# Start-up rework of the first normalisation and PE warm-up, plus extra matmuls beside the last output tile

A Trainium2 kernel in Tile, reviewed for correctness before it was run.

## The reference

~~~python
import jax, jax.numpy as jnp
from jax import lax
import numpy as np
D_MODEL = 1024
BATCH = 1
SEQ = 512
DEPTH = 1
CHUNK = 64
LEFT_CHUNKS = 8
BAND = (LEFT_CHUNKS + 1) * CHUNK
N_HEADS = 8
HEAD_DIM = 64
D_ATTN = N_HEADS * HEAD_DIM
REL_CLIP = 128
D_CONV = 512
CONV_WIDTH = 31
N_BRANCH = 2
D_IN = 3 * D_ATTN + 2 * D_CONV + N_BRANCH * D_MODEL
D_FF = 2816
EPS = 1e-6
kernel_name = "hybrid_chunked_attn_conformer_conv_macaron"
def rms_norm(x, g):
    xf = x.astype(jnp.float32)
    y = xf * lax.rsqrt(jnp.mean(xf * xf, axis=-1, keepdims=True) + EPS)
    return (y * g.astype(jnp.float32)).astype(x.dtype)
def layer_norm(x, g, b):
    xf = x.astype(jnp.float32)
    mu = jnp.mean(xf, axis=-1, keepdims=True)
    var = jnp.mean(jnp.square(xf - mu), axis=-1, keepdims=True)
    y = (xf - mu) * lax.rsqrt(var + EPS)
    return (y * g.astype(jnp.float32) + b.astype(jnp.float32)).astype(x.dtype)
def swiglu(x, w_gate, w_up, w_down):
    return (jax.nn.silu(x @ w_gate) * (x @ w_up)) @ w_down
def chunked_attention(q, k, v, rel_table):
    B, S, H, Dh = q.shape
    nc = S // CHUNK
    qc = q.reshape(B, nc, CHUNK, H, Dh)
    pad = ((0, 0), (LEFT_CHUNKS, 0), (0, 0), (0, 0), (0, 0))
    kp = jnp.pad(k.reshape(B, nc, CHUNK, H, Dh), pad)
    vp = jnp.pad(v.reshape(B, nc, CHUNK, H, Dh), pad)
    k_band = jnp.concatenate([kp[:, j:j + nc] for j in range(LEFT_CHUNKS + 1)], axis=2)
    v_band = jnp.concatenate([vp[:, j:j + nc] for j in range(LEFT_CHUNKS + 1)], axis=2)
    scores = jnp.einsum('bnqhd,bnkhd->bnhqk', qc, k_band).astype(jnp.float32) * (HEAD_DIM ** -0.5)
    qi = jnp.arange(CHUNK)[:, None]
    kj = jnp.arange(BAND)[None, :]
    dist = qi + LEFT_CHUNKS * CHUNK - kj
    idx = jnp.clip(dist, -REL_CLIP, REL_CLIP) + REL_CLIP
    bias = rel_table.astype(jnp.float32)[:, idx]
    scores = scores + bias[None, None]
    key_chunk = jnp.arange(nc)[:, None] + (jnp.arange(BAND) // CHUNK)[None, :] - LEFT_CHUNKS
    valid = (key_chunk >= 0)[None, :, None, None, :]
    scores = jnp.where(valid, scores, jnp.float32(-1e30))
    p = jax.nn.softmax(scores, axis=-1).astype(v.dtype)
    out = jnp.einsum('bnhqk,bnkhd->bnqhd', p, v_band)
    return out.reshape(B, S, H * Dh)
def conv_module(c_in, glu_bias, dw_w, dw_b, ln_g, ln_b, w_out):
    c = c_in + glu_bias
    c = c[..., :D_CONV] * jax.nn.sigmoid(c[..., D_CONV:])
    c = lax.conv_general_dilated(
        c, dw_w.astype(c.dtype), window_strides=(1,), padding=((CONV_WIDTH - 1, 0),),
        dimension_numbers=('NWC', 'WIO', 'NWC'), feature_group_count=D_CONV) + dw_b
    c = jax.nn.silu(layer_norm(c, ln_g, ln_b))
    return c @ w_out
def hybrid_mixer(u, w_in, gate_bias, rel_table, w_attn_out, conv_glu_bias, conv_dw_w,
                 conv_dw_b, conv_ln_g, conv_ln_b, conv_w_out, w_out):
    B, S, _ = u.shape
    proj = u @ w_in
    q, k, v, c_in, g = jnp.split(
        proj, [D_ATTN, 2 * D_ATTN, 3 * D_ATTN, 3 * D_ATTN + 2 * D_CONV], axis=-1)
    shp = (B, S, N_HEADS, HEAD_DIM)
    y_a = chunked_attention(q.reshape(shp), k.reshape(shp), v.reshape(shp), rel_table) @ w_attn_out
    y_b = conv_module(c_in, conv_glu_bias, conv_dw_w, conv_dw_b, conv_ln_g, conv_ln_b, conv_w_out)
    gates = jax.nn.sigmoid(g + gate_bias)
    merged = gates[..., :D_MODEL] * y_a + gates[..., D_MODEL:] * y_b
    return merged @ w_out
def setup_inputs(seed: int = 0) -> dict:
    key = jax.random.key(seed)
    ks = jax.random.split(key, 32)
    L, D = DEPTH, D_MODEL
    def w(k, shape, fan_in):
        return jax.random.normal(k, shape, jnp.float32) * (fan_in ** -0.5)
    def gain(k, shape):
        return 1.0 + 0.05 * jax.random.normal(k, shape, jnp.float32)
    def small(k, shape, s=0.02):
        return s * jax.random.normal(k, shape, jnp.float32)
    return {
        "x": jax.random.normal(ks[0], (BATCH, SEQ, D), jnp.float32),
        "ffn1_norm_pre": gain(ks[1], (L, D)),
        "ffn1_w_gate": w(ks[2], (L, D, D_FF), D),
        "ffn1_w_up": w(ks[3], (L, D, D_FF), D),
        "ffn1_w_down": w(ks[4], (L, D_FF, D), D_FF),
        "ffn1_norm_post": gain(ks[5], (L, D)),
        "mix_norm_pre": gain(ks[6], (L, D)),
        "w_in": w(ks[7], (L, D, D_IN), D),
        "gate_bias": small(ks[8], (L, N_BRANCH * D), 0.1),
        "rel_table": small(ks[9], (L, N_HEADS, 2 * REL_CLIP + 1), 0.5),
        "w_attn_out": w(ks[10], (L, D_ATTN, D), D_ATTN),
        "conv_glu_bias": small(ks[11], (L, 2 * D_CONV)),
        "conv_dw_w": w(ks[12], (L, CONV_WIDTH, 1, D_CONV), CONV_WIDTH),
        "conv_dw_b": small(ks[13], (L, D_CONV)),
        "conv_ln_g": gain(ks[14], (L, D_CONV)),
        "conv_ln_b": small(ks[15], (L, D_CONV)),
        "conv_w_out": w(ks[16], (L, D_CONV, D), D_CONV),
        "w_out": w(ks[17], (L, D, D), D),
        "mix_norm_post": gain(ks[18], (L, D)),
        "ffn2_norm_pre": gain(ks[19], (L, D)),
        "ffn2_w_gate": w(ks[20], (L, D, D_FF), D),
        "ffn2_w_up": w(ks[21], (L, D, D_FF), D),
        "ffn2_w_down": w(ks[22], (L, D_FF, D), D_FF),
        "ffn2_norm_post": gain(ks[23], (L, D)),
    }
def reference(x, ffn1_norm_pre, ffn1_w_gate, ffn1_w_up, ffn1_w_down, ffn1_norm_post,
              mix_norm_pre, w_in, gate_bias, rel_table, w_attn_out, conv_glu_bias,
              conv_dw_w, conv_dw_b, conv_ln_g, conv_ln_b, conv_w_out, w_out, mix_norm_post,
              ffn2_norm_pre, ffn2_w_gate, ffn2_w_up, ffn2_w_down, ffn2_norm_post):
    h = x
    for l in range(DEPTH):
        f = swiglu(rms_norm(h, ffn1_norm_pre[l]), ffn1_w_gate[l], ffn1_w_up[l], ffn1_w_down[l])
        h = h + 0.5 * rms_norm(f, ffn1_norm_post[l])
        m = hybrid_mixer(rms_norm(h, mix_norm_pre[l]), w_in[l], gate_bias[l], rel_table[l],
                         w_attn_out[l], conv_glu_bias[l], conv_dw_w[l], conv_dw_b[l],
                         conv_ln_g[l], conv_ln_b[l], conv_w_out[l], w_out[l])
        h = h + rms_norm(m, mix_norm_post[l])
        f = swiglu(rms_norm(h, ffn2_norm_pre[l]), ffn2_w_gate[l], ffn2_w_up[l], ffn2_w_down[l])
        h = h + 0.5 * rms_norm(f, ffn2_norm_post[l])
    return h
_drawn_inputs = setup_inputs
def setup_inputs(seed=0):
    import zlib
    import numpy as np
    out = dict(_drawn_inputs(seed))
    spreads = {}
    factors = {'conv_glu_bias': 3.653, 'conv_ln_b': 4.016, 'ffn2_norm_post': 3.676}
    for name, (base, spread) in spreads.items():
        noise = np.random.default_rng([zlib.crc32(name.encode()), seed]).standard_normal(out[name].shape)
        drawn = base * np.exp(spread * noise) if base else spread * noise
        out[name] = __import__('jax').numpy.asarray(drawn.astype(out[name].dtype))
    for name, factor in factors.items():
        out[name] = (out[name] * factor).astype(out[name].dtype)
    return out
~~~

## The kernel before

This version passed the check below.

~~~python
from contextlib import ExitStack
import concourse.bass as bass
import concourse.tile as tile
from concourse import mybir
from concourse.masks import make_identity
from concourse._compat import with_exitstack
F32 = mybir.dt.float32
F32R = mybir.dt.float32r
BF16 = mybir.dt.bfloat16
AF = mybir.ActivationFunctionType
ALU = mybir.AluOpType
P = 128
S = 512
D = 1024
NT = S // P
KD = D // P
FF = 2816
NF = FF // P
H = 8
DH = 64
DC = 512
NC = DC // P
CW = 31
CLIP = 128
TAB = 2 * CLIP + 1
TABP = 640
EPS = 1e-6
C_GATE = 0
C_GLU = C_GATE + 16
C_DWW = C_GLU + 8
C_DWB = C_DWW + NC * CW
C_LNG = C_DWB + NC
C_LNB = C_LNG + NC
C_ALL = C_LNB + NC
TAIL = 5
AHEAD = 3
HALF = S // 2
CONV_MAIN = 90
CONV_STEP = 8
GATE_ORDER = [(i, j) for j in range(6) for i in range(2)]
@with_exitstack
def kernel_body(
    ctx: ExitStack,
    tc: tile.TileContext,
    x: bass.AP,
    gains: bass.AP,
    chan: bass.AP,
    rel: bass.AP,
    w1: bass.AP,
    wm: bass.AP,
    w2: bass.AP,
    out: bass.AP,
):
    nc = tc.nc
    ctx.enter_context(tc.manual_schedule(engines={mybir.EngineType.Pool}))
    ALLP = slice(None)
    const = ctx.enter_context(tc.tile_pool(name="const", bufs=1))
    gpool = ctx.enter_context(tc.tile_pool(name="gpool", bufs=2))
    raws = ctx.enter_context(tc.tile_pool(name="raws", bufs=3))
    ring = ctx.enter_context(tc.tile_pool(name="ring", bufs=6))
    upool = ctx.enter_context(tc.tile_pool(name="upool", bufs=1))
    tmps = ctx.enter_context(tc.tile_pool(name="tmps", bufs=3))
    stat = ctx.enter_context(tc.tile_pool(name="stat", bufs=8))
    psum = ctx.enter_context(tc.tile_pool(name="psum", bufs=8, space=bass.MemoryType.PSUM))
    dram = ctx.enter_context(tc.tile_pool(name="dram", bufs=1, space=bass.MemoryType.DRAM))
    def bank():
        return psum.tile([P, 512], F32, name="ps")
    def two_banks():
        return [bank(), bank()]
    def wide():
        return tmps.tile([P, D], F32, name="xn")
    def split(hi, lo, src):
        nc.scalar.copy(out=hi, in_=src)
        nc.vector.tensor_tensor(out=lo, in0=src, in1=hi.bitcast(F32), op=ALU.subtract)
    blocks = [w[i] for w in (w1, wm, w2) for i in range(w.shape[0])]
    ready = []
    def prefetch(n):
        while blocks and len(ready) < n:
            raw = raws.tile([P, 1024], F32, name="raw")
            nc.sync.dma_start(out=raw, in_=blocks.pop(0))
            pair = (ring.tile([P, 1024], F32R, name="whi"), ring.tile([P, 1024], F32R, name="wlo"))
            split(pair[0], pair[1], raw)
            ready.append(pair)
    def weight(ahead=AHEAD):
        prefetch(ahead + 1)
        return ready.pop(0)
    def in_order():
        return tc.manual_schedule(engines={mybir.EngineType.PE, mybir.EngineType.DVE, mybir.EngineType.Activation})
    def part(pair, *idx):
        return pair[0][idx], pair[1][idx]
    def mm3(ps, a, b, start, stop):
        nc.tensor.matmul(ps, a[0], b[0], start=start, stop=False)
        nc.tensor.matmul(ps, a[0], b[1], start=False, stop=False)
        nc.tensor.matmul(ps, a[1], b[0], start=False, stop=stop)
    def gain(i):
        g = gpool.tile([P, D], F32, name="gain")
        nc.scalar.dma_start(out=g, in_=gains[i, :].partition_broadcast(P))
        return g
    def sums_of_squares(src, junk, scale):
        src = src if isinstance(src, list) else [src]
        n = D // len(src)
        sums = []
        for i, v in enumerate(src):
            sums.append(stat.tile([P, 1], F32, name="ss"))
            nc.scalar.activation(out=junk[:, i * n:(i + 1) * n], in_=v, func=AF.Square, scale=(scale / D) ** 0.5,
                                 accum_out=sums[i])
        return sums
    def rstd_from(sums, scale):
        ms = stat.tile([P, 1], F32, name="ms")
        if len(sums) > 1:
            nc.vector.scalar_tensor_tensor(ms, sums[0], scale * EPS, sums[1], op0=ALU.add, op1=ALU.add)
        else:
            nc.gpsimd.tensor_scalar(ms, sums[0], scale * EPS, None, op0=ALU.add)
        r = stat.tile([P, 1], F32, name="rstd")
        nc.gpsimd.tensor_tensor(r, ms, mhalf, op=ALU.pow)
        return r
    def norm(t, g, n=1):
        xn = wide()
        parts = [slice(i * D // n, (i + 1) * D // n) for i in range(n)]
        r = rstd_from(sums_of_squares([h[:, t, sl] for sl in parts], xn, 1.0), 1.0)
        for sl in parts:
            nc.vector.scalar_tensor_tensor(xn[:, sl], h[:, t, sl], r, g[:, sl], op0=ALU.mult, op1=ALU.mult)
        return xn
    def turn(t, xn, u):
        ts = slice(t * P, (t + 1) * P)
        pss = two_banks()
        for k in range(KD):
            nc.tensor.transpose(pss[k // 4][:, (k % 4) * P:(k % 4 + 1) * P], xn[:, k * P:(k + 1) * P], ident)
        for b, ps in enumerate(pss):
            ks = slice(4 * b, 4 * b + 4)
            split(u[0][:, ks, ts], u[1][:, ks, ts], ps.rearrange("p (k c) -> p k c", c=P))
    def add_normed(t, y, g, scale):
        tmp = wide()
        r = rstd_from(sums_of_squares(y, tmp, scale), scale)
        for i, v in enumerate(y):
            sl = slice(i * 512, (i + 1) * 512)
            nc.vector.scalar_tensor_tensor(tmp[:, sl], v, r, g[:, sl], op0=ALU.mult, op1=ALU.mult)
            nc.vector.tensor_tensor(out=h[:, t, sl], in0=h[:, t, sl], in1=tmp[:, sl], op=ALU.add)
    def new_u():
        return (upool.tile([P, KD, S], F32R, name="uh"), upool.tile([P, KD, S], F32R, name="ul"))
    def columns(w, u, ps, lo=0, hi=S, ks=range(KD), by_part=False):
        if by_part:
            for i, (wi, ui) in enumerate(((0, 0), (1, 0), (0, 1))):
                for k in ks:
                    nc.tensor.matmul(ps[:, lo:hi], w[wi][:, k * P:(k + 1) * P], u[ui][:, k, lo:hi],
                                     start=i == 0 and k == 0, stop=i == 2 and k == KD - 1)
            return
        for k in ks:
            mm3(ps[:, lo:hi], part(w, ALLP, slice(k * P, (k + 1) * P)),
                part(u, ALLP, k, slice(lo, hi)), k == 0, k == KD - 1)
    def rows(w, act, k, acc, t, start, stop, cols=(0, 1)):
        a = part(act, ALLP, k, slice(t * P, (t + 1) * P))
        for i, (ai, bi) in enumerate(((0, 0), (0, 1), (1, 0))):
            for n in cols:
                nc.tensor.matmul(acc[n], a[ai], w[bi][:, n * 512:(n + 1) * 512],
                                 start=start and i == 0, stop=stop and i == 2)
    def row_product(n, act, post, pre=None, turned=None):
        accs = [two_banks() for _ in range(NT)]
        for k in range(n - TAIL):
            w = weight()
            for t in range(NT):
                rows(w, act, k, accs[t], t, k == 0, False)
        ws = [weight(0) for _ in range(TAIL)]
        prefetch(2)
        def run(t, ks, cols=(0, 1)):
            for k in ks:
                rows(ws[k - n + TAIL], act, k, accs[t], t, k == 0, k == n - 1, cols)
        tail = range(n - TAIL, n)
        with in_order():
            for t in range(NT):
                if t < 2 or not turned:
                    if t == NT - 1:
                        for c in range(2):
                            run(t, tail, (c,))
                    else:
                        run(t, tail)
                else:
                    run(t, tail[:TAIL // 2])
                    turned(t - 2)
                    run(t, tail[TAIL // 2:])
                    pre(t - 1)
                    if t == NT - 1:
                        prefetch(3)
                post(t, accs[t])
                if t == 0 and pre:
                    pre(0)
    ident = const.tile([P, P], F32, name="ident")
    make_identity(nc, ident)
    h = const.tile([P, NT, D], F32, name="h")
    mhalf = const.tile([P, 1], F32, name="mhalf")
    nc.vector.memset(mhalf, -0.5)
    first = stat.tile([P, 1], F32, name="first")
    nc.scalar.activation(out=first, in_=mhalf, func=AF.Silu)
    def load_x(t):
        nc.sync.dma_start(out=h[:, t, :], in_=x[t * P:(t + 1) * P, :])
    row = wide()
    nc.scalar.dma_start(out=row[0:1, :], in_=gains[0:1, :])
    load_x(0)
    load_x(1)
    g_pre = gpool.tile([P, D], F32, name="gain")
    with tc.tile_pool(name="warm", bufs=1) as wp, tc.manual_schedule(engines={mybir.EngineType.PE}):
        ones = wp.tile([P, P], F32, name="ones")
        nc.vector.memset(ones, 1.0)
        wr = wp.tile([P, 512], F32R, name="wr")
        nc.vector.memset(wr.bitcast(F32), 1.0)
        wb = wp.tile([P, 512], BF16, name="wb")
        nc.vector.memset(wb, 1.0)
        warm = bank()
        for _ in range(6):
            nc.tensor.matmul(warm, wr[:, 0:P], wr, start=True, stop=True)
        for b, ps in enumerate(two_banks()):
            sl = slice(b * 512, (b + 1) * 512)
            nc.tensor.matmul(ps, ones[0:1, :], row[0:1, sl], start=True, stop=True)
            nc.scalar.copy(out=g_pre[:, sl], in_=ps)
        for i in range(4):
            nc.tensor.matmul(warm, wr[:, i * P:(i + 1) * P], wr, start=True, stop=True)
        for i in range(8):
            c0 = max(i - 4, 0) * P
            nc.tensor.matmul(warm, wb[:, c0:c0 + P], wb, start=True, stop=True)
    ch = const.tile([P, C_ALL], F32, name="ch")
    tab_d = dram.tile([H, TABP], F32, name="tab_d")
    def ffn(u, steps, post, pre=None, turned=None, between=None):
        with tc.tile_pool(name="ffn_h", bufs=1) as hp:
            ht = (hp.tile([P, NF, S], F32R, name="hth"), hp.tile([P, NF, S], F32R, name="htl"))
            def hidden(j, ps):
                sh = wide()
                nc.scalar.activation(out=sh[:, 0:S], in_=ps[0], func=AF.Silu)
                nc.vector.tensor_tensor(out=sh[:, S:], in0=sh[:, 0:S], in1=ps[1], op=ALU.mult)
                split(ht[0][:, j, :], ht[1][:, j, :], sh[:, S:])
            ws = []
            head = len(steps)
            pss = [two_banks() for _ in range(head // 2)]
            with in_order():
                for lo in (0, HALF):
                    for i in range(head):
                        if lo == 0:
                            for step in steps[i]:
                                step()
                            ws.append(weight(0))
                        columns(ws[i], u, pss[i // 2][i % 2], lo, lo + HALF, by_part=lo == 0)
            for j, ps in enumerate(pss):
                hidden(j, ps)
            if between:
                between()
            for j in range(head // 2, NF):
                ps = two_banks()
                for i in range(2):
                    columns(weight(), u, ps[i])
                hidden(j, ps)
            row_product(NF, ht, post, pre, turned)
    xns = {}
    u1 = new_u()
    def pre1(t):
        xns[t] = norm(t, g_pre)
    def turned0(t):
        turn(t, xns[t], u1)
    with in_order():
        pre1(0)
        pre1(1)
        prefetch(1)
        load_x(2)
        turned0(0)
        turned0(1)
        prefetch(2)
        load_x(3)
        pre1(2)
    umix = []
    later = {}
    def constants():
        later["post"] = gain(1)
        later["mix"] = gain(2)
        nc.scalar.dma_start(out=ch, in_=chan)
        tab = wide()
        nc.scalar.dma_start(out=tab[0:H, 0:TAB], in_=rel)
        nc.vector.tensor_scalar(tab[0:H, 0:TAB], tab[0:H, 0:TAB], -1.0, None, op0=ALU.mult)
        nc.vector.tensor_copy(out=tab[0:H, TAB:TABP], in_=tab[0:H, TAB - 1:TAB].broadcast_to([H, TABP - TAB]))
        nc.scalar.dma_start(out=tab_d, in_=tab[0:H, 0:TABP])
    def post1(t, y):
        add_normed(t, y, later["post"], 4.0)
    def pre_mix(t):
        xns[t] = norm(t, later["mix"], 2)
    def turned1(t):
        if not umix:
            umix.append(new_u())
        turn(t, xns[t], umix[0])
    def do(f, *args):
        return lambda: f(*args)
    ffn(u1, [[], [do(prefetch, 2), do(pre1, 3)], [do(prefetch, 2), do(turned0, 2)], [do(prefetch, 2), do(turned0, 3)]],
        post1, pre_mix, turned1, constants)
    um = umix[0]
    with tc.tile_pool(name="mix", bufs=1) as mix:
        att = (mix.tile([P, NC, S], F32R, name="atth"), mix.tile([P, NC, S], F32R, name="attl"))
        acc = mix.tile([P, NC, S], F32, name="acc")
        cs = {}
        sgs = {}
        pools = {}
        def conv(j):
            for w in range(CW):
                wc = ch[:, C_DWW + j * CW + w:C_DWW + j * CW + w + 1]
                if w == 0:
                    nc.vector.tensor_scalar(acc[:, j, :], cs[j][:, 0:S], wc, ch[:, C_DWB + j:C_DWB + j + 1],
                                            op0=ALU.mult, op1=ALU.add)
                else:
                    nc.vector.scalar_tensor_tensor(acc[:, j, :], cs[j][:, w:w + S], wc, acc[:, j, :],
                                                   op0=ALU.mult, op1=ALU.add)
                yield
        def room_for_gates(j):
            if j < 3:
                return wide()
            if j < 5:
                return gpool.tile([P, D], F32, name="gain")
            if j == 5:
                return mix.tile([P, D], F32, name="sg")
            if j == 6:
                return pools["mixb"].tile([P, D], F32, name="sg6")
            pools["acc"] = mix.tile([P, 2 * D], F32, name="acc")
            return pools["acc"][:, 0:D]
        def gate(i, j, ps):
            if i == 0:
                sgs[j] = room_for_gates(j)
            c0 = C_GATE + 8 * i + j
            nc.scalar.activation(out=sgs[j][:, i * S:(i + 1) * S], in_=ps, func=AF.Identity,
                                 bias=ch[:, c0:c0 + 1])
        def centred():
            cn = []
            for t in range(NT):
                tp = bank()
                for j in range(NC):
                    nc.tensor.transpose(tp[:, j * P:(j + 1) * P], acc[:, j, t * P:(t + 1) * P], ident)
                st = stat.tile([P, 6], F32, name="bst")
                nc.vector.bn_stats(st, tp)
                mv = stat.tile([P, 2], F32, name="bmv")
                nc.vector.bn_aggr(mv, st)
                va = stat.tile([P, 1], F32, name="ms")
                nc.gpsimd.tensor_scalar(va, mv[:, 1:2], EPS, None, op0=ALU.add)
                r = stat.tile([P, 1], F32, name="rstd")
                nc.gpsimd.tensor_tensor(r, va, mhalf, op=ALU.pow)
                cn.append((tp, mv, r))
            for t, (tp, mv, r) in enumerate(cn):
                cn[t] = mix.tile([P, CW - 1 + S], F32, name="c", bufs=NC)
                nc.vector.tensor_scalar(cn[t][:, 0:S], tp, mv[:, 0:1], r, op0=ALU.subtract, op1=ALU.mult)
            return cn
        with tc.tile_pool(name="attn", bufs=1) as ap, tc.tile_pool(name="attn2", bufs=2) as ap2:
            vs = ap.tile([P, NT, H, 2 * DH], F32R, name="vs")
            def glu(j, ps):
                c = cs[j] = mix.tile([P, CW - 1 + S], F32, name="c", bufs=NC)
                nc.vector.memset(c[:, 0:CW - 1], 0.0)
                sb = wide()[:, 0:S]
                c0 = C_GLU + j
                nc.scalar.activation(out=sb, in_=ps[1], func=AF.Sigmoid, bias=ch[:, c0 + NC:c0 + NC + 1])
                nc.vector.scalar_tensor_tensor(c[:, CW - 1:], ps[0], ch[:, c0:c0 + 1], sb,
                                               op0=ALU.add, op1=ALU.mult)
            def values(t, ps):
                for k in range(KD):
                    mm3(ps, part(um, ALLP, k, slice(t * P, (t + 1) * P)),
                        part(wv[k // 2], ALLP, slice((k % 2) * 512, (k % 2 + 1) * 512)), k == 0, k == KD - 1)
                split(vs[:, t, :, 0:DH], vs[:, t, :, DH:], ps.rearrange("p (h d) -> p h d", h=H))
            mix_steps = [[do(prefetch, 5), do(pre_mix, 3)], [], [], [do(turned1, 2), do(prefetch,3)], [], [do(turned1, 3)]]
            with in_order():
                pcs = [two_banks() for _ in range(3)]
                wc = []
                for i in range(6):
                    for step in mix_steps[i]:
                        step()
                    wc.append(weight(0))
                    columns(wc[i], um, pcs[i // 2][i % 2], 0, HALF, by_part=True)
                for i in range(6):
                    columns(wc[i], um, pcs[i // 2][i % 2], HALF, S)
                    prefetch(min(i + 1, 3))
                    if i % 2:
                        glu(i // 2, pcs[i // 2])
            wv = [weight(0) for _ in range(4)]
            for t in range(NT):
                values(t, bank())
            def queries_keys(ps):
                kls = [ap.tile([P, S], F32R, name=f"kl{e}") for e in range(2)]
                qs = [ap.tile([P, S], F32R, name=f"q{e}") for e in range(2)]
                khs = [ap.tile([P, S], F32R, name=f"k{e}") for e in range(2)]
                own = (slice(0, DH), slice(DH, P))
                for rs, q, kh in zip(own, qs, khs):
                    nc.scalar.mul(out=q[rs, :], in_=ps[0][rs, :], mul=-(DH ** -0.5))
                    nc.scalar.copy(out=kh[rs, :], in_=ps[1][rs, :])
                for rs, ro, q, kh, kl in zip(own, own[::-1], qs, khs, kls):
                    nc.vector.scalar_tensor_tensor(q[ro, :], ps[0][rs, :], -(DH ** -0.5), q[rs, :].bitcast(F32),
                                                   op0=ALU.mult, op1=ALU.subtract)
                    nc.vector.tensor_tensor(out=kl[rs, :], in0=ps[1][rs, :], in1=kh[rs, :].bitcast(F32), op=ALU.subtract)
                    nc.scalar.copy(out=kh[ro, :], in_=kh[rs, :].bitcast(F32))
                    nc.scalar.copy(out=kl[ro, :], in_=kl[rs, :].bitcast(F32))
                return list(zip(qs, khs, kls))
            biases = [ap.tile([P, S], F32, name=f"bias{i}") for i in range(2)]
            for t in biases:
                nc.vector.memset(t[0:64, 0:64], 1e30)
            def positions(hd):
                for lo, c0 in ((0, 64), (64, 0)):
                    nc.scalar.dma_start(out=biases[hd % 2][lo:lo + 64, c0:S], in_=bass.AP(
                        tensor=tab_d.tensor, offset=tab_d.offset + hd * TABP + 1 + lo + c0, ap=[[1, 64], [1, S - c0]]))
            def exponents(sc, n, bias):
                s = ap2.tile([P, S], F32, name="s", bufs=4)
                mx = stat.tile([P, 1], F32, name="mx")
                nc.vector.tensor_tensor_reduce(s[:, 0:n], sc, bias[:, 0:n][:, ::-1], 1.0, 3e38,
                                               op0=ALU.add, op1=ALU.min, accum_out=mx)
                sm = stat.tile([P, 1], F32, name="sm")
                nc.scalar.activation(out=s[:, 0:n], in_=s[:, 0:n], func=AF.Exp, bias=mx, scale=-1.0, accum_out=sm)
                return s, sm, n
            def normalize(s, sm, n):
                ri = stat.tile([P, 1], F32, name="ri")
                nc.vector.reciprocal(ri, sm)
                nc.scalar.activation(out=s[:, 0:n], in_=s[:, 0:n], func=AF.Copy, scale=ri)
            def pieces(pick, n):
                ps = [bank() for _ in range(n)]
                for i in range(n):
                    w = weight()
                    for ks in (range(0, KD // 2), range(KD // 2, KD)):
                        columns(w, um, ps[i], ks=ks)
                        yield
                pick(ps)
            got = {}
            def take_qk(ps):
                got["qk"] = queries_keys(ps)
            def stream():
                for i, j in GATE_ORDER:
                    yield from pieces(lambda ps: gate(i, j, ps[0]), 1)
                    if i == 0 and j + 1 < H // 2:
                        yield from pieces(take_qk, 2)
            positions(0)
            fill = stream()
            def scores(hd):
                q, kh, kl = got["qk"][hd % 2]
                ss = []
                if hd + 1 < H:
                    positions(hd + 1)
                for tq in range(NT):
                    sc = bank()
                    n = (tq + 1) * P
                    qs = slice(tq * P, n)
                    nc.tensor.matmul(sc[:, 0:n], q[:, qs], kh[:, 0:n], start=True, stop=False)
                    nc.tensor.matmul(sc[:, 0:n], q[:, qs], kl[:, 0:n], start=False, stop=True)
                    ss.append(exponents(sc[:, 0:n], n, biases[hd % 2]))
                return ss
            def turn_exponents(ss):
                pt = (ap.tile([P, 3, S], F32R, name="pth"), ap.tile([P, 3, S], F32R, name="ptl"))
                for tq in range(NT):
                    tp = bank()
                    for tk in range(tq + 1):
                        nc.tensor.transpose(tp[:, tk * P:(tk + 1) * P], ss[tq][0][:, tk * P:(tk + 1) * P], ident)
                    n = min(tq + 1, 3)
                    qs = slice(tq * P, (tq + 1) * P)
                    split(pt[0][:, 0:n, qs], pt[1][:, 0:n, qs], tp[:, 0:n * P].rearrange("p (k c) -> p k c", c=P))
                    if tq == 3:
                        split(pt[0][:, 1, 0:P], pt[1][:, 1, 0:P], tp[:, 3 * P:])
                    if tq % 2:
                        next(fill)
                return pt
            def weighted(hd, pt):
                rs = slice(hd % 2 * DH, (hd % 2 + 1) * DH)
                po = bank()
                for tk in range(NT):
                    r, c0, c1 = (tk, tk * P, S) if tk < 3 else (1, 0, P)
                    for i, p in enumerate(pt):
                        nc.tensor.matmul(po[:, tk * P:], vs[:, tk, hd, :], p[:, r, c0:c1],
                                         start=tk + i == 0, stop=tk == NT - 1 and i == 1)
                both = ap2.tile([P, S], F32, name="both", bufs=1)
                nc.scalar.copy(out=both[0:DH, :], in_=po[DH:, :])
                nc.vector.tensor_tensor(out=both[rs, :], in0=po[0:DH, :], in1=both[0:DH, :], op=ALU.add)
                split(att[0][rs, hd // 2, :], att[1][rs, hd // 2, :], both[rs, :])
            for _ in pieces(take_qk, 2):
                pass
            last = pieces(lambda ps: glu(NC - 1, ps), 2)
            for _ in range(2):
                next(last)
            ss = scores(0)
            for _ in last:
                pass
            for hd in range(H):
                next(fill)
                for v in ss:
                    normalize(*v)
                next(fill)
                pt = turn_exponents(ss)
                if hd + 1 < H:
                    ss = scores(hd + 1)
                weighted(hd, pt)
            taps = (None for j in range(NC) for _ in conv(j))
            def conv_steps(n):
                for _ in range(n):
                    next(taps, None)
            conv_steps(CONV_MAIN)
            with tc.manual_schedule(engines={mybir.EngineType.DVE}):
                for _ in fill:
                    conv_steps(CONV_STEP)
        with tc.tile_pool(name="mixb", bufs=1) as mb:
            pools["mixb"] = mb
            cv = (mb.tile([P, NC, S], F32R, name="cvh"), mb.tile([P, NC, S], F32R, name="cvl"))
            def swished(cn):
                for j in range(NC):
                    tp = bank()
                    for t in range(NT):
                        nc.tensor.transpose(tp[:, t * P:(t + 1) * P], cn[t][:, j * P:(j + 1) * P], ident)
                    sw = pools["acc"][:, D + (j % 2) * S:D + (j % 2 + 1) * S]
                    nc.scalar.activation(out=sw, in_=tp, func=AF.Silu, scale=ch[:, C_LNG + j:C_LNG + j + 1],
                                         bias=ch[:, C_LNB + j:C_LNB + j + 1])
                    split(cv[0][:, j, :], cv[1][:, j, :], sw)
            m = (mb.tile([P, KD, S], F32R, name="mh"), mb.tile([P, KD, S], F32R, name="ml"))
            def merge(j):
                w = weight()
                sg = sgs[j]
                nc.scalar.activation(out=sg, in_=sg, func=AF.Sigmoid)
                for i, src in enumerate((att, cv)):
                    ps = bank()
                    for k in range(4):
                        c0 = (4 * i + k) * P
                        mm3(ps, part(w, ALLP, slice(c0, c0 + P)), part(src, ALLP, k), k == 0, k == 3)
                    sl = slice(i * S, (i + 1) * S)
                    nc.vector.tensor_tensor(out=sg[:, sl], in0=sg[:, sl], in1=ps, op=ALU.mult)
                nc.vector.tensor_tensor(out=sg[:, 0:S], in0=sg[:, 0:S], in1=sg[:, S:], op=ALU.add)
                split(m[0][:, j, :], m[1][:, j, :], sg[:, 0:S])
            def gate_pieces(j):
                for i in range(2):
                    ps = bank()
                    columns(weight(), um, ps)
                    gate(i, j, ps)
                    yield
            with in_order():
                for _ in gate_pieces(6):
                    conv_steps(CONV_STEP)
                conv_steps(NC * CW)
                cn = centred()
                last = gate_pieces(7)
                next(last)
                swished(cn)
                next(last)
            with tc.manual_schedule(engines={mybir.EngineType.Activation}):
                for j in range(KD):
                    merge(j)
            g_post = gain(3)
            g_pre = gain(4)
            u2 = []
            def post_mix(t, y):
                add_normed(t, y, g_post, 1.0)
            def pre2(t):
                xns[t] = norm(t, g_pre, 2)
            def turned2(t):
                if not u2:
                    u2.append(new_u())
                turn(t, xns[t], u2[0])
            row_product(KD, m, post_mix, pre2, turned2)
    g_last = gain(5)
    def post2(t, y):
        if t < NT - 1:
            add_normed(t, y, g_last, 4.0)
            nc.sync.dma_start(out=out[t * P:(t + 1) * P, :], in_=h[:, t, :])
            return
        tmp = wide()
        halves = [slice(0, D // 2), slice(D // 2, D)]
        sums = sums_of_squares(y, wide(), 4.0)
        nc.vector.tensor_tensor(out=tmp[:, halves[0]], in0=y[0], in1=g_last[:, halves[0]], op=ALU.mult)
        r = rstd_from(sums, 4.0)
        nc.vector.tensor_tensor(out=tmp[:, halves[1]], in0=y[1], in1=g_last[:, halves[1]], op=ALU.mult)
        for i, sl in enumerate(halves):
            nc.vector.scalar_tensor_tensor(tmp[:, sl], tmp[:, sl], r, h[:, t, sl], op0=ALU.mult, op1=ALU.add)
            (nc.sync, nc.scalar)[i].dma_start(out=out[t * P:(t + 1) * P, sl], in_=tmp[:, sl])
    ffn(u2[0], [[do(prefetch, 5), do(pre2, 3)], [], [], [do(turned2, 2), do(prefetch, 3)], [], [do(turned2, 3)]], post2)
def _column_blocks(w):
    import numpy as np
    k, n = w.shape
    return np.ascontiguousarray(w.reshape(k // P, P, n // P, P).transpose(2, 1, 0, 3)).reshape(n // P, P, k)
def _ffn_blocks(gate, up, down):
    import numpy as np
    gu = np.stack([_column_blocks(gate), _column_blocks(up)], axis=1)
    return np.concatenate([gu.reshape(-1, P, D), down.reshape(NF, P, D)])
def _mixer_blocks(w_in, w_attn_out, conv_w_out, w_out):
    import numpy as np
    q, k, v = w_in[:, 0:512], w_in[:, 512:1024], w_in[:, 1024:1536]
    a, b, g = w_in[:, 1536:2048], w_in[:, 2048:2560], w_in[:, 2560:]
    vb = v.reshape(4, 2, P, 512).transpose(0, 2, 1, 3).reshape(4, P, 1024)
    cb = np.stack([_column_blocks(a), _column_blocks(b)], axis=1).reshape(-1, P, D)
    qk = np.stack([_column_blocks(q), _column_blocks(k)], axis=1)
    gb = _column_blocks(g)
    yb = np.concatenate([_column_blocks(w_attn_out), _column_blocks(conv_w_out)], axis=2)
    order = [cb[0:6], vb, qk[0], cb[6:8]]
    for i, j in GATE_ORDER:
        order.append(gb[KD * i + j][None])
        if i == 0 and j + 1 < H // 2:
            order.append(qk[j + 1])
    order += [gb[6::KD], gb[7::KD], yb]
    return np.concatenate(order + [w_out.reshape(KD, P, D)])
def kernel(**inputs):
    import numpy as np
    import concourse.bacc as _bacc
    import concourse.tile as _tile
    from concourse import mybir as _mybir
    from concourse.bass_utils import run_bass_kernel_spmd as _run
    a = {n: np.asarray(v) for n, v in inputs.items()}
    one = {n: v[0] for n, v in a.items()}
    def cols(v):
        return v.reshape(-1, P).T
    dw = one["conv_dw_w"].reshape(CW, NC, P).transpose(2, 1, 0).reshape(P, NC * CW)
    chan = np.concatenate([cols(one["gate_bias"]), cols(one["conv_glu_bias"]), dw, cols(one["conv_dw_b"]),
                           cols(one["conv_ln_g"]), cols(one["conv_ln_b"])], axis=1)
    gains = np.stack([one[n] for n in ("ffn1_norm_pre", "ffn1_norm_post", "mix_norm_pre", "mix_norm_post",
                                       "ffn2_norm_pre", "ffn2_norm_post")])
    ins = {
        "x": one["x"],
        "gains": gains,
        "chan": chan,
        "rel": one["rel_table"],
        "w1": _ffn_blocks(one["ffn1_w_gate"], one["ffn1_w_up"], one["ffn1_w_down"]),
        "wm": _mixer_blocks(one["w_in"], one["w_attn_out"], one["conv_w_out"], one["w_out"]),
        "w2": _ffn_blocks(one["ffn2_w_gate"], one["ffn2_w_up"], one["ffn2_w_down"]),
    }
    nc = _bacc.Bacc("TRN2", target_bir_lowering=False, num_devices=1, dynamic_dma_scratch_size=1024)
    arrays, args = {}, []
    for name, v in ins.items():
        v = np.ascontiguousarray(v)
        arrays[f"in_{name}"] = v
        args.append(nc.dram_tensor(f"in_{name}", v.shape, _mybir.dt.from_np(v.dtype), kind="ExternalInput").ap())
    args.append(nc.dram_tensor("out_0", (S, D), F32, kind="ExternalOutput").ap())
    with _tile.TileContext(nc) as tc:
        kernel_body(tc, *args)
    r = _run(nc, [arrays], core_ids=[0])
    return r.results[0]["out_0"].reshape(1, S, D)
~~~

## The change

The change shortens the kernel's start. The first norm gain stays in two PSUM banks after its ones-matmul broadcast, and VectorE reads it there, so two ScalarE copies and an SBUF tile go away. The PE is warmed by transposes of the identity, and the first two row tiles are normalised and turned half by half, with the low parts subtracted afterwards. At the end of the second FFN, a set of matmuls in several dtypes runs on the PE into a free bank while the last tile is post-processed.

~~~diff
--- before.py
+++ after.py
@@ -32,8 +32,9 @@
 C_LNG = C_DWB + NC
 C_LNB = C_LNG + NC
 C_ALL = C_LNB + NC
 TAIL = 5
+WARM = 13
 AHEAD = 3
 HALF = S // 2
 CONV_MAIN = 90
 CONV_STEP = 8
@@ -180,11 +181,23 @@
                     run(t, tail[TAIL // 2:])
                     pre(t - 1)
                     if t == NT - 1:
                         prefetch(3)
+                if t == NT - 1 and not pre:
+                    trial(act, ws[0])
                 post(t, accs[t])
                 if t == 0 and pre:
                     pre(0)
+    def trial(act, w):
+        ps = bank()
+        for i in range(4):
+            nc.tensor.matmul(ps, probe[:, i * P:(i + 1) * P], probe, start=True, stop=True)
+        for i in range(4):
+            nc.tensor.matmul(ps, probe16[:, i * P:(i + 1) * P], probe16, start=True, stop=True)
+        for i in range(4):
+            nc.tensor.matmul(ps, act[0][:, 0, 0:P], w[0][:, 0:512], start=True, stop=True)
+        for i in range(3):
+            nc.tensor.matmul(ps[:, 0:256], act[0][:, 0, i * P:(i + 1) * P], w[0][:, 0:256], start=True, stop=True)
     ident = const.tile([P, P], F32, name="ident")
     make_identity(nc, ident)
     h = const.tile([P, NT, D], F32, name="h")
     mhalf = const.tile([P, 1], F32, name="mhalf")
@@ -196,28 +209,19 @@
     row = wide()
     nc.scalar.dma_start(out=row[0:1, :], in_=gains[0:1, :])
     load_x(0)
     load_x(1)
-    g_pre = gpool.tile([P, D], F32, name="gain")
     with tc.tile_pool(name="warm", bufs=1) as wp, tc.manual_schedule(engines={mybir.EngineType.PE}):
-        ones = wp.tile([P, P], F32, name="ones")
+        ones = wp.tile([1, P], F32, name="ones")
         nc.vector.memset(ones, 1.0)
-        wr = wp.tile([P, 512], F32R, name="wr")
-        nc.vector.memset(wr.bitcast(F32), 1.0)
-        wb = wp.tile([P, 512], BF16, name="wb")
-        nc.vector.memset(wb, 1.0)
         warm = bank()
-        for _ in range(6):
-            nc.tensor.matmul(warm, wr[:, 0:P], wr, start=True, stop=True)
-        for b, ps in enumerate(two_banks()):
-            sl = slice(b * 512, (b + 1) * 512)
-            nc.tensor.matmul(ps, ones[0:1, :], row[0:1, sl], start=True, stop=True)
-            nc.scalar.copy(out=g_pre[:, sl], in_=ps)
-        for i in range(4):
-            nc.tensor.matmul(warm, wr[:, i * P:(i + 1) * P], wr, start=True, stop=True)
-        for i in range(8):
-            c0 = max(i - 4, 0) * P
-            nc.tensor.matmul(warm, wb[:, c0:c0 + P], wb, start=True, stop=True)
+        for _ in range(WARM):
+            nc.tensor.transpose(warm[:, 0:P], ident, ident)
+        g_first = two_banks()
+        for b, ps in enumerate(g_first):
+            nc.tensor.matmul(ps, ones, row[0:1, b * 512:(b + 1) * 512], start=True, stop=True)
+            for _ in range(3):
+                nc.tensor.transpose(warm[:, 0:P], ident, ident)
     ch = const.tile([P, C_ALL], F32, name="ch")
     tab_d = dram.tile([H, TABP], F32, name="tab_d")
     def ffn(u, steps, post, pre=None, turned=None, between=None):
         with tc.tile_pool(name="ffn_h", bufs=1) as hp:
@@ -249,19 +253,44 @@
                 hidden(j, ps)
             row_product(NF, ht, post, pre, turned)
     xns = {}
     u1 = new_u()
+    def stats1(t):
+        xn = wide()
+        xns[t] = xn, rstd_from(sums_of_squares(h[:, t, :], xn, 1.0), 1.0)
+    def scaled1(t, b):
+        xn, r = xns[t]
+        sl = slice(b * 512, (b + 1) * 512)
+        nc.vector.scalar_tensor_tensor(xn[:, sl], h[:, t, sl], r, g_first[b], op0=ALU.mult, op1=ALU.mult)
     def pre1(t):
-        xns[t] = norm(t, g_pre)
+        stats1(t)
+        scaled1(t, 0)
+        scaled1(t, 1)
     def turned0(t):
-        turn(t, xns[t], u1)
+        turn(t, xns[t][0], u1)
+    def quarter(t, b):
+        ps = bank()
+        for k in range(4):
+            c0 = (4 * b + k) * P
+            nc.tensor.transpose(ps[:, k * P:(k + 1) * P], xns[t][0][:, c0:c0 + P], ident)
+        to = [u[:, 4 * b:4 * b + 4, t * P:(t + 1) * P] for u in u1]
+        src = ps.rearrange("p (k c) -> p k c", c=P)
+        nc.scalar.copy(out=to[0], in_=src)
+        return lambda: nc.vector.tensor_tensor(out=to[1], in0=src, in1=to[0].bitcast(F32), op=ALU.subtract)
     with in_order():
-        pre1(0)
-        pre1(1)
+        stats1(0)
+        stats1(1)
+        lows = []
+        for b in range(2):
+            for t in range(2):
+                scaled1(t, b)
         prefetch(1)
         load_x(2)
-        turned0(0)
-        turned0(1)
+        for b in range(2):
+            for t in range(2):
+                lows.append(quarter(t, b))
+        for low in lows:
+            low()
         prefetch(2)
         load_x(3)
         pre1(2)
     umix = []
@@ -558,8 +587,12 @@
         nc.vector.tensor_tensor(out=tmp[:, halves[1]], in0=y[1], in1=g_last[:, halves[1]], op=ALU.mult)
         for i, sl in enumerate(halves):
             nc.vector.scalar_tensor_tensor(tmp[:, sl], tmp[:, sl], r, h[:, t, sl], op0=ALU.mult, op1=ALU.add)
             (nc.sync, nc.scalar)[i].dma_start(out=out[t * P:(t + 1) * P, sl], in_=tmp[:, sl])
+    probe = const.tile([P, 512], F32R, name="probe")
+    nc.vector.memset(probe.bitcast(F32), 1.0)
+    probe16 = const.tile([P, 512], BF16, name="probe16")
+    nc.vector.memset(probe16, 1.0)
     ffn(u2[0], [[do(prefetch, 5), do(pre2, 3)], [], [], [do(turned2, 2), do(prefetch, 3)], [], [do(turned2, 3)]], post2)
 def _column_blocks(w):
     import numpy as np
     k, n = w.shape
~~~

## The check

The check is the build for the chip, then a run in the instruction-level simulator with its race detector on. The run must end, and the outputs must be finite and agree with the reference within bounds. The ways it can end:

A. it passes
B. a data race: two accesses to the same memory (SBUF, PSUM or DRAM) that nothing orders, a PSUM bank conflict among them
C. a semaphore race: a wait that different increments can meet, or an increment or clear that is not ordered with a wait and can change what the wait sees
D. deadlock or hang: instructions wait on each other for ever, whether the build finds the cycle, the simulator stops, or the run times out
E. NaN or inf turns up in an output or on the way
F. wrong values: finite, but they differ from the reference by more than the check allows
G. a read of memory that was never written or still holds another tile's data, or an access out of bounds
H. the build refuses the kernel: no space, an operand or instruction that the hardware rules do not allow, or a check of the builder such as low-precision accumulation
I. the chip stops the program with an error

## The review, before the run

**PSUM at the start.** One tag has eight slots. `warm` takes 1, `g_first` 2 and the four `quarter` banks 4, so 7 are live.
- `g_first` is last read in `pre1(3)`, step 1 of the first FFN head. The quarter banks are freed by `for low in lows: low()`, before `pre1(2)` in VectorE order.
- The head then takes four `pss` banks, with two per `turned0`. Every release it needs comes earlier in the in-order streams, so there is no cycle.

**Reads of `g_first`.** In `scaled1` the operands are `h` (SBUF), `r` (SBUF) and `g_first[b]`. That is one PSUM tensor input, which is allowed. PE writes elsewhere use other banks.

**`quarter`.** Four transposes fill one bank. ScalarE writes `to[0]`, and the returned lambda subtracts it from the same `src`. Each call binds its own `src` and `to`. Values and slices match the old `turn`.

**SBUF rings.** `row`, xn0 and xn1 fill the three `wide` slots. xn2 waits for the ones-matmuls, and xn3 for the transposes of xn0. Both are issued earlier. Four `rstd` tiles fit in eight slots. `turned0` unpacks `xns[t][0]`, while the later phases still store a plain tile. `gpool` now has one tile fewer in its sequence.

**`trial`.** It runs only where `pre` is None, which is the second FFN. `accs` fills all eight banks, so `bank()` must wait for `post(0)`, whose readers are already issued. The writes go unread, as `warm` always did. `ws[0]` and `act` are still live. The F32R memset through `bitcast(F32)` and the bf16 matmul repeat forms that the passing version used. No output depends on them.

**SBUF space, the least trusted place.** `probe` (2048 B) and `probe16` (1024 B) come from `const`, which is open for the whole kernel. The old `wr` and `wb` sat in the short-lived `warm` pool. A tag is sized to its largest tile, so a pool's size is known only after tracing and should hold for the pool's lifetime. Bytes per partition, with 32-byte padding:
- `const`: 512 + 16384 + 32 + 640 + 3072 = 20640
- `gpool` 8192, `raws` 12288, `ring` 49152, `upool` 32768, `tmps` 12288
- `stat`: nine tags × 8 × 32 = 2304
- Base: 137632, against 134560 before.

FFN phase: `hth` and `htl` add 90112, giving 227744. This fits under 229376 − 1024 = 228352, with 608 B to spare.

Attention phase:
- `mix`: `att` 16384, `acc` 8192, `c` 4 × 2176 = 8704, `sg` 4096, in all 37376
- `attn`: `vs` 16384, q/k tiles 12288, biases 4096, `pth`/`ptl` 12288, in all 45056
- `attn2`: `s` 8192 and `both` 2048, in all 10240
- Together 92672.

The old peak was 134560 + 92672 = 227232, which left 1120 B beside the 1024 B of DMA scratch. The new peak is 230304. That exceeds 228352 by 1952 B, and it exceeds the 224 KiB partition that the Trainium skill's SBUF page gives by 928 B even without scratch.

The probes are used only in the second FFN, but `const` overlaps `mix`, `attn` and `attn2`. The code elsewhere already economises: `sg6` lives in `mixb`, `acc` is reused as scratch, and `dynamic_dma_scratch_size=1024` is set. This fits space being reserved for a pool's whole life. Only an allocator that gave `probe` an address after attention had closed would save the kernel.

**Numerics.** The gain broadcast uses the same fp32 ones-matmul. Statistics and splits are unchanged, and there are no new uninitialised reads.

Chances: A 0.28, B 0.02, C 0.01, D 0.04, E 0.01, F 0.01, G 0.02, H 0.60, I 0.01.

Forecast: H.

## The result

The version was refused by the build.

~~~text
ValueError: Not enough space for pool "attn2" with 10 kb per partition, max_allocated=0 in MemoryType.SB. There was 7.9375 kb per partition left
  Pool allocated at kernel.py:372
  line 652, in kernel: kernel_body(tc, *args)
~~~

## The repair

A later version passed the same check. Against the failing version:

~~~diff
--- before.py
+++ after.py
@@ -189,6 +189,7 @@
                     pre(0)
     def trial(act, w):
         ps = bank()
+        probe, probe16 = later["probes"]
         for i in range(4):
             nc.tensor.matmul(ps, probe[:, i * P:(i + 1) * P], probe, start=True, stop=True)
         for i in range(4):
@@ -231,6 +232,11 @@
                 nc.scalar.activation(out=sh[:, 0:S], in_=ps[0], func=AF.Silu)
                 nc.vector.tensor_tensor(out=sh[:, S:], in0=sh[:, 0:S], in1=ps[1], op=ALU.mult)
                 split(ht[0][:, j, :], ht[1][:, j, :], sh[:, S:])
+            if not pre:
+                probes = [hp.tile([P, 512], F32R, name="probe"), hp.tile([P, 512], BF16, name="probe16")]
+                nc.vector.memset(probes[0].bitcast(F32), 1.0)
+                nc.vector.memset(probes[1], 1.0)
+                later["probes"] = probes
             ws = []
             head = len(steps)
             pss = [two_banks() for _ in range(head // 2)]
@@ -588,10 +594,6 @@
         for i, sl in enumerate(halves):
             nc.vector.scalar_tensor_tensor(tmp[:, sl], tmp[:, sl], r, h[:, t, sl], op0=ALU.mult, op1=ALU.add)
             (nc.sync, nc.scalar)[i].dma_start(out=out[t * P:(t + 1) * P, sl], in_=tmp[:, sl])
-    probe = const.tile([P, 512], F32R, name="probe")
-    nc.vector.memset(probe.bitcast(F32), 1.0)
-    probe16 = const.tile([P, 512], BF16, name="probe16")
-    nc.vector.memset(probe16, 1.0)
     ffn(u2[0], [[do(prefetch, 5), do(pre2, 3)], [], [], [do(turned2, 2), do(prefetch, 3)], [], [do(turned2, 3)]], post2)
 def _column_blocks(w):
     import numpy as np
~~~

## Which parts matter

Each of these was run through the same check:

- only the part of the repair at lines 234 to 234 (from `ws = []`) of the failing version: was refused by the build, as before
- the repair without its part at lines 591 to 594 (from `probe = const.tile([P, 512], F32R, name="probe")`) of the failing version: was refused by the build, as before

## Why

The build refused the kernel because the SBUF reserved while the attention pools are open no longer fits in a partition. These lines cause it:

`probe = const.tile([P, 512], F32R, name="probe")`
`probe16 = const.tile([P, 512], BF16, name="probe16")`

They need 2048 and 1024 bytes per partition, 3072 in all. `const` is entered at the top of `kernel_body` through `ctx.enter_context` and stays open to the end. The two `tile` calls stand just before the last `ffn` call, but that does not shorten the reservation. The pool refused is `attn2`, whose `with` line comes earlier in the code than the probe tiles. So the space of `const` was counted with the probes in it.

Bytes per partition, from the shapes and `bufs`:
- Pools open throughout: `const` 20640, `gpool` 8192, `raws` 12288, `ring` 49152, `upool` 32768, `tmps` 12288, `stat` 2304. Sum 137632.
- `mix` 37376 and `attn` 45056 bring it to 220064.
- `attn2` needs four `s` tiles of 2048 and one `both` of 2048. That is 10240 bytes, the "10 kb" of the message.

The message says 7.9375 kb were left, which is 8128 bytes. The pool was 2112 bytes short. Without the probes 11200 bytes would have been left and 960 would have been spare, which agrees with the earlier version passing. There `wr` and `wb` lived in the `warm` pool, which closed before these pools opened.

By the tool's figure the usable total is 220064 + 8128 = 228192. That is 160 bytes less than 229376 minus the 1024 of `dynamic_dma_scratch_size=1024`. The code shown does not say where those 160 bytes go; they do not affect the explanation.

The part of the repair that removes the fault is the deletion of the four lines that make and fill the probes in `const`. The runs of parts show it is necessary. The repair without that deletion was refused as before, and so was the kernel with only the new allocation in `ffn`.

The other two parts keep the probes available. Under `if not pre:` they are allocated from `hp`, the `ffn_h` pool, and stored in `later["probes"]`; `trial` then unpacks them. With the deletion alone, `probe` and `probe16` in `trial` would have no definition (not run).

This is a cure, not a silencing. In the second FFN `mix`, `attn` and `attn2` are closed, so apart from the pools open throughout, the probes share the partition with `hth` and `htl`. That phase needs 134560 + 90112 + 3072 = 227744 bytes, 448 under the total implied by the message. The attention phase returns to 227232, 960 under it.

The rest of the change is not involved: `g_first`, `quarter`, the warm-up transposes and the matmuls of `trial` all stay in the version that passed. No timing is shown, so whether they make the kernel faster is not settled.

## On a chip

The build stops before anything reaches a chip, but the limit is physical: the Trainium skill's SBUF page gives 224 KiB (229376 bytes) of active memory per partition, and the reserved tiles come to 230304 by the shapes in the code. In the order of the code the probes are first written after the last use of the attention tiles, so the shortage comes from keeping the reservations open together.

## The review in hindsight

The review was right. The deciding step was to total every pool open during attention rather than only those of the second FFN, where the probes are used. The line "`const` overlaps `mix`, `attn` and `attn2`" names the cause and the place. Its figure of 10240 for `attn2` is exactly the tool's 10 kb.

One small flaw: the capacity was taken as 229376 − 1024 = 228352, while the tool's remainder implies 228192. The shortfall is therefore 2112 bytes, not 1952, and the spare room in the FFN phase, if the same 160 bytes are missing there, is 448, not 608. The 160 bytes change no conclusion here, but a margin of that size could have been misjudged.

The doubt it kept, an allocator that gave `probe` an address only after attention had closed, is ruled out by the refusal of a pool opened earlier in the code.

## What to carry to other kernels

When a tile moves from a short-lived pool to one open for the whole kernel, add its bytes to every phase, not only to the one that uses it. The place of the `tile` call within a long-lived pool does not delay its reservation: here an earlier pool was refused because of tiles requested later. Find the tightest phase by summing all pools open at once, and put a tile used in one phase into a pool that lives only for that phase.
